# S5, gated linear attention and Mamba mixers with squared-ReLU feed-forward block

A Trainium2 kernel in Tile, and a series of changes to it. Each change is traced through the code, then its result is given.

The kernel runs three token mixers over 1024 tokens plus 16 meta tokens, projects their outputs with `w_out`, and applies a layer norm, a squared-ReLU feed-forward and a second layer norm. The operands of the `w_out` product and of the feed-forward are split by `split` into a high and a low float32r part, and `mm3` sums three products of them in PSUM. Part of the feed-forward is a Strassen-type scheme of seven products, whose operands pass through rotating pools (`slots` for weight pairs, "raw" for loaded blocks, "ar" for activations) and through `T_d` in DRAM, which stores row differences. Work is written as lists of small units that are called in a chosen order. Tile derives the semaphores from the accesses in code order, and a tile waits at its first write until a slot of its tag has been released.

## The inputs

The reference program's inputs, by name, type and shape:

~~~text
x: float32 [1, 1024, 1024]
meta_tokens: float32 [16, 1024]
w_in: float32 [1, 1024, 3078]
hgrn_lb_logits: float32 [1, 384]
hgrn_norm_w: float32 [1, 64]
m2_conv_w: float32 [1, 4, 896]
m2_conv_b: float32 [1, 896]
m2_dt_bias: float32 [1, 6]
m2_a_log: float32 [1, 6]
m2_d: float32 [1, 6]
m2_norm_w: float32 [1, 384]
s5_a_re: float32 [1, 16, 64]
s5_a_im: float32 [1, 16, 64]
s5_log_dt: float32 [1, 16]
s5_b_re: float32 [1, 16, 64, 16]
s5_b_im: float32 [1, 16, 64, 16]
s5_c_re: float32 [1, 16, 16, 64]
s5_c_im: float32 [1, 16, 16, 64]
s5_d: float32 [1, 256]
s5_glu_w: float32 [1, 256, 256]
s5_glu_b: float32 [1, 256]
w_out: float32 [1, 1024, 1024]
ln1_g: float32 [1, 1024]
ln1_b: float32 [1, 1024]
w_mlp_in: float32 [1, 1024, 4096]
w_mlp_out: float32 [1, 4096, 1024]
ln2_g: float32 [1, 1024]
ln2_b: float32 [1, 1024]
~~~

## The kernel

This version passes the check below. Parts that the changes do not touch are left out, as marked.

~~~python
from contextlib import ExitStack
import concourse.bass as bass
import concourse.tile as tile
from concourse import mybir
from concourse._compat import with_exitstack
F32 = mybir.dt.float32
F32R = mybir.dt.float32r
I32 = mybir.dt.int32
AF = mybir.ActivationFunctionType
ALU = mybir.AluOpType
AX = mybir.AxisListType
PSUM = bass.MemoryType.PSUM
DRAM = bass.MemoryType.DRAM
D = 1024
SEQ = 1024
META = 16
NPRE = 4
T = SEQ + META
KD = D // 128
DFF = 4096
ALPHA = 2.0 ** 0.25
LN_EPS = 1e-5
RMS_EPS = 1e-6
S5_MAX_RE = -1e-4
NCH = SEQ // 128
SL = 8
SJ = T // SL
MAGIC = 1.5 * 2.0 ** 23
TWO_PI = 6.283185307179586
GELU_C = 0.7978845608028654
_PACK = [("convw", 28), ("convb", 7), ("lbl", 3), ("hnw", 1), ("s5d", 2), ("glub", 2),
         ("are", 8), ("aim", 8), ("ldt", 8), ("bre", 128), ("bim", 128), ("cre", 128), ("cim", 128),
         ("dtb", 6), ("alog", 6), ("md", 6), ("mnw", 384)]
POFF = {}
# ... lines 35 to 38 left out
NPACK = _o
HALF = SEQ // 2
# ... lines 41 to 54 left out
def tile_trunk(ctx, tc, xT, x_tok, w_vdt, w_ch, w_out, w_mi, w_mo, glu_w, pack, kconst,
               ln_gb, out, dbg=None):
    nc = tc.nc
    V, S, G, PE = nc.vector, nc.scalar, nc.gpsimd, nc.tensor
    dbg = dbg or {}
    def dump(name, ap):
        if name in dbg:
            nc.sync.dma_start(out=dbg[name], in_=ap)
    def tt(e, out, a, b, op):
        e.tensor_tensor(out=out, in0=a, in1=b, op=op)
    def mul(e, out, a, b):
        e.tensor_tensor(out=out, in0=a, in1=b, op=ALU.mult)
    def add(e, out, a, b):
        e.tensor_tensor(out=out, in0=a, in1=b, op=ALU.add)
    def sub(e, out, a, b):
        e.tensor_tensor(out=out, in0=a, in1=b, op=ALU.subtract)
    def stt(out, a, s, b, op0, op1):
        V.scalar_tensor_tensor(out=out, in0=a, scalar=s, in1=b, op0=op0, op1=op1)
    def ts(e, out, a, s1, s2=None, op0=ALU.mult, op1=None):
        if s2 is None:
            e.tensor_scalar(out=out, in0=a, scalar1=s1, scalar2=None, op0=op0)
        else:
            e.tensor_scalar(out=out, in0=a, scalar1=s1, scalar2=s2, op0=op0, op1=op1)
    def split(hi, lo, src, e=V):
        S.copy(hi, src)
        sub(e, lo, src, hi.bitcast(F32))
    def scale(out, src, col):
        S.activation(out=out, in_=src, func=AF.Identity, scale=col)
    def mm3(out, wh, wl, xh, xl, start, stop, **kw):
        PE.matmul(out, wh, xh, start=start, stop=False, **kw)
        PE.matmul(out, wh, xl, start=False, stop=False, **kw)
        PE.matmul(out, wl, xh, start=False, stop=stop, **kw)
    const = ctx.enter_context(tc.tile_pool(name="const", bufs=1))
    small = ctx.enter_context(tc.tile_pool(name="small", bufs=2))
    dram = ctx.enter_context(tc.tile_pool(name="dram", bufs=1, space=DRAM))
    sgp = ctx.enter_context(tc.tile_pool(name="sig", bufs=3, side="right"))
    cmx = ExitStack()
    cm = cmx.enter_context(tc.tile_pool(name="cm", bufs=1, side="right"))
    pk = cm.tile([128, NPACK], F32, name="pk")
    ident = const.tile([128, 128], F32, name="ident")
    kc = cm.tile([128, 706], F32, name="kc")
# ... lines 96 to 107 left out
    def rsqrt(out, x, n):
        i = small.tile([128, 8], F32, tag="rs_i", name="rs_i")
        h = small.tile([128, 8], F32, tag="rs_h", name="rs_h")
        t = small.tile([128, 8], F32, tag="rs_t", name="rs_t")
# ... lines 112 to 122 left out
    eps = const.tile([128, 2], F32, name="eps")
    V.memset(eps[:, 0:1], LN_EPS)
    V.memset(eps[:, 1:2], RMS_EPS)
    def rsqrt_log(out, x, n, scale, e):
        h = small.tile([128, 8], F32, tag="rs_h", name="rs_h")
        t = small.tile([128, 8], F32, tag="rs_t", name="rs_t")
        y = small.tile([128, 8], F32, tag="rs_i", name="rs_y")
# ... lines 130 to 140 left out
    rings = [lambda: wpool.tile([128, 512], F32, tag="raw", name="raw")]
    def load_raw(src):
        rings.append(rings.pop(0))
        raw = rings[-1]()
        nc.sync.dma_start(out=raw, in_=src)
        return raw
    def load_h(src, dst=None):
        return split_w(load_raw(src), dst)
    def split_w(raw, dst=None):
        if dst is None:
            slots.append(slots.pop(0))
            pool = slots[-1]
            hi = pool.tile([128, 512], F32R, tag="hi", name="hi")
            lo = pool.tile([128, 512], F32R, tag="lo", name="lo")
# ... lines 155 to 157 left out
        return hi, lo
    def load_w(src):
        return [load_h(src[:, 512 * j:512 * j + 512]) for j in range(2)]
    def kslices(w):
        return [[p.rearrange("p (k m) -> p k m", k=4)[:, k] for p in h] for h in w for k in range(4)]
    wpool = ctx.enter_context(tc.tile_pool(name="w", bufs=4))
    slots += [wpool] * 4
    def stage():
        return sgp.tile([128, 512], F32, tag="sig", name="sig")
# ... lines 167 to 169 left out
    for nm, n in (("x1", HALF), ("x0", H0)):
        xpool = xs_ctx.enter_context(tc.tile_pool(name=nm, bufs=1))
        xs.insert(0, [xpool.tile([128, KD, n], F32R, name=nm + p) for p in "hl"])
    def xcols(k, c0, n):
        half, o = (0, 0) if c0 < H0 else (1, H0)
        return [p[:, k, c0 - o:c0 - o + n] for p in xs[half]]
    hg = ExitStack()
    hpool = hg.enter_context(tc.tile_pool(name="hg", bufs=1, side="right", reuse_waits="tile"))
    NH = NCH // 2
    vt = [hpool.tile([128, 384], F32, name=f"v{t}") for t in range(NH + 1)]
    v_d = dram.tile([NH, 128, 384], F32, name="v_d")
    zf_d = dram.tile([128, 3, HALF], F32, name="zf_d")
    kf_d = dram.tile([128, 3, HALF], F32, name="kf_d")
    qr_d = dram.tile([128, 3, HALF], F32, name="qr_d")
    mb_small = cm.tile([128, 9, 6], F32, name="dtraw")
    G.memset(mb_small, 0.0)
    def tok(t):
        return (0, META) if t == 0 else (META + 128 * (t - 1), 128)
    stgx = ExitStack()
    stg = stgx.enter_context(tc.tile_pool(name="stg", bufs=1))
    s5 = ExitStack()
    spool = s5.enter_context(tc.tile_pool(name="s5", bufs=1))
    st0 = ExitStack()
    wv = st0.enter_context(tc.tile_pool(name="wv", bufs=1, side="right"))
    wvh = wv.tile([128, KD, 390], F32R, name="wvh")
    wvl = wv.tile([128, KD, 390], F32R, name="wvl")
    ps0 = st0.enter_context(tc.tile_pool(name="ps0", bufs=8, space=PSUM))
    pv = {t: ps0.tile([128, 512], F32, tag="pv", name="pv") for t in range(1, 9)}
    for k in range(KD):
        wr = wv.tile([128, 390], F32, tag="wvr", name="wvr", bufs=2)
        nc.sync.dma_start(out=wr, in_=w_vdt[:, k, :])
        xr = wv.tile([128, T], F32, tag="xr", name="xr", bufs=2)
# ... lines 202 to 222 left out
    p0 = ps0.tile([128, 512], F32, tag="pv", name="pv")
# ... lines 224 to 228 left out
    zq = hg.enter_context(tc.tile_pool(name="zq", bufs=1, side="right", reuse_waits="tile"))
    zf = zq.tile([128, 3, META + HALF], F32, name="zf")
    kf = zq.tile([128, 3, META + HALF], F32, name="kf")
    qr = zq.tile([128, 3, HALF], F32, name="qr")
    psM = ctx.enter_context(tc.tile_pool(name="psM", bufs=1, space=PSUM, reuse_waits="tile"))
    psG = ctx.enter_context(tc.tile_pool(name="psG", bufs=3, space=PSUM, reuse_waits="tile"))
    def pg():
        return psG.tile([128, 512], F32, tag="g", name="pg")
    def pm(tag, bufs):
        return psM.tile([128, 512], F32, tag=tag, name="pm_" + tag, bufs=bufs)
    def p_sc():
        return pm("sc", 2)
    def p_tr():
        return pm("tr", 1)
    def p_o():
        return pm("o", 2)
# ... lines 245 to 251 left out
    u_d = dram.tile([2, 128, SL, SJ], F32, name="u_d")
    y_d = dram.tile([2, 128, SL, SJ], F32, name="y_d")
    mixA_d = dram.tile([128, 3, SEQ], F32, name="mixA_d")
    mixC_d = dram.tile([128, 2, SEQ], F32, name="mixC_d")
    def exp_small(out, x):
        k = spool.tile([128, 8], F32, name="ex_k", tag="ex_k")
        r = spool.tile([128, 8], F32, name="ex_r", tag="ex_r")
# ... lines 259 to 270 left out
    def s5_params():
        n8 = lambda nm: spool.tile([128, 8], F32, name=nm)
# ... lines 273 to 328 left out
    def bc(a, shape, axes):
        for ax in axes:
            a = a.unsqueeze(ax)
        return a.to_broadcast(shape)
    S5T = {}
    def s5_small():
        cs, sn, mag, lr, li, sre, sim = s5_params()
        tmp = [spool.tile([128, 128], F32, name=f"cts{i}") for i in range(2)]
        sh = [128, 8, 16]
        bbr = spool.tile(sh, F32, name="bbr")
        bbi = spool.tile(sh, F32, name="bbi")
        cmul(V, bbr, bbi, bc(sre, sh, [2]), bc(sim, sh, [2]), pc("bre", 8), pc("bim", 8), [8, 16], tmp)
        pwr = spool.tile([128, 8, 9], F32, name="pwr")
        pwi = spool.tile([128, 8, 9], F32, name="pwi")
# ... lines 343 to 351 left out
        e8 = [spool.tile([128, 8, 1], F32, name=f"e8{i}") for i in range(6)]
# ... lines 353 to 357 left out
        rho = spool.tile([128, 8], F32, name="rho")
# ... lines 359 to 361 left out
        ncr = spool.tile([128, 8, 16], F32, name="ncr")
        ts(V, ncr, pc("cre", 8), -1.0)
        S5T.update(bbr=bbr, bbi=bbi, pwr=pwr, pwi=pwi, e8=a, rho=rho, ncr=ncr)
    def s5_tables(ct):
        i4 = slice(4 * ct, 4 * ct + 4)
        tg = [spool.tile([128, 576], F32, tag=f"ctg{i}", name=f"ctg{i}") for i in range(2)]
        er = spool.tile([128, 4, SJ + 1], F32, tag="er", name="er")
        ei = spool.tile([128, 4, SJ + 1], F32, tag="ei", name="ei")
# ... lines 370 to 382 left out
        wt = spool.tile([128, 2, 4, 8, 16], F32, tag="bufA", name="wt")
# ... lines 384 to 386 left out
        cpr = spool.tile(sh5, F32, tag="cpr", name="cpr")
        cpn = spool.tile(sh5, F32, tag="cpn", name="cpn")
# ... lines 389 to 392 left out
    def s5_weights(ct, K):
        wt, cpr, cpn = K["wt"], K["cpr"], K["cpn"]
        W = spool.tile([128, 4, 2, 128], F32, tag="W5", name="W5")
# ... lines 396 to 402 left out
        Tz = spool.tile([128, 8, 128], F32, tag="Tz", name="Tz")
        for g2 in range(2):
            KS = spool.tile([16, 4, 240], F32, tag="bufC", name="KS")
# ... lines 406 to 418 left out
    def s5_in(ct):
        U = sp2.tile([128, 8, SJ], F32, tag="U5", name="U5")
# ... lines 421 to 424 left out
    def s5_half(ct, K, U):
        W, er, ei = K["W"], K["er"], K["ei"]
        ta = spool.tile([128, 2, 4, SJ], F32, tag="bufA", name="ta5")
        tb = spool.tile([128, 2, 4, SJ], F32, tag="bufC", name="tb5")
# ... lines 429 to 446 left out
        X = ta
        V.memset(X[:, :, :, 0:1], 0.0)
        n = SJ - 1
        tg = [spool.tile([128, 576], F32, tag=f"ctg{i}", name=f"ctg{i}") for i in range(2)]
        cmul(V, X[:, 0, :, 1:SJ], X[:, 1, :, 1:SJ], z[:, 0, :, 0:n], z[:, 1, :, 0:n],
             er[:, :, 1:SJ], ei[:, :, 1:SJ], [4, n], tg)
        Y = spool.tile([128, 8, SJ], F32, tag="bufC", name="Y5")
# ... lines 454 to 466 left out
        y = sp2.tile([128, T], F32, name=f"g2{ct}")
        p = sp2.tile([128, T], F32, tag="uch", name="gp")
# ... lines 469 to 478 left out
    def s5_glu(g2):
        gw = sp2.tile([128, 2, 256], F32, name="gw")
        nc.sync.dma_start(out=gw, in_=glu_w)
        for co in range(2):
            mc = spool.tile([128, SEQ], F32, tag="bufC", name="mc")
            for tb in range(2):
# ... lines 485 to 490 left out
                sg = sp2.tile([128, 512], F32, tag="glus", name="glus")
# ... lines 492 to 495 left out
            dump(f"mixC{co}", mc)
    def ev_to(dst):
        def f(ps, c0, n):
            S.copy(dst[:, c0:c0 + n], ps)
        return f
    lb = cm.tile([128, 3], F32, name="lb")
    oml = cm.tile([128, 3], F32, name="oml")
    def hg_bounds():
        lbl = pc("lbl")
        mx = cm.tile([128, 3], F32, name="lbmx")
        ex = cm.tile([128, 3], F32, name="lbex")
        rc = cm.tile([128, 3], F32, name="lbrc")
# ... lines 508 to 515 left out
        def f(ps, c0, n):
            near = c0 < META + HALF
            a = zf[:, ct, c0:c0 + n] if near else stage()
            k = kf[:, ct, c0:c0 + n] if near else stage()
            S.activation(out=a, in_=ps, func=AF.Sigmoid)
            S.activation(out=k, in_=ps, func=AF.Sigmoid, scale=-1.0)
            S.activation(out=a, in_=a, func=AF.Identity, scale=oml[:, ct:ct + 1], bias=lb[:, ct:ct + 1])
            if not near:
                nc.sync.dma_start(out=zf_d[:, ct], in_=a)
                nc.sync.dma_start(out=kf_d[:, ct], in_=k)
        return f
    def ev_q(ct):
        def f(ps, c0, n):
            sg = stage()
            S.activation(out=sg, in_=ps, func=AF.Sigmoid)
            if c0 < META + HALF:
                mul(V, qr[:, ct], sg, ps)
            else:
                mul(V, sg, sg, ps)
                nc.sync.dma_start(out=qr_d[:, ct], in_=sg)
        return f
    def ev_u(uch):
        def f(ps, c0, n):
            j0, nj = c0 // SL, n // SL
            S.copy(uch[:, :, j0:j0 + nj], ps.rearrange("p (j s) -> p s j", s=SL))
        return f
    xb_d = dram.tile([128, 7, T], F32, name="xb_d")
    convw, convb = pc("convw", 7), pc("convb")
    def proj_xbc(ct):
        raw = stg.tile([128, T + 3], F32, tag="craw", name="craw", bufs=2)
        V.memset(raw[:, 0:3], 0.0)
        gemm_ch(14 + ct, TB3, ev_to(raw[:, 3:T + 3]))
        cv = stg.tile([128, T], F32, tag="cv", name="cv", bufs=2)
# ... lines 549 to 555 left out
    sp2 = s5.enter_context(tc.tile_pool(name="s5b", bufs=1, reuse_waits="tile"))
    hg_bounds()
    def proj_u(ct):
        uch = sp2.tile([128, SL, SJ], F32, tag="uch", name="uch")
        gemm_ch(ct, TB3, ev_u(uch))
        nc.sync.dma_start(out=u_d[ct], in_=uch)
    proj_u(0)
    U = s5_in(0)
# ... lines 564 to 570 left out
    U = s5_in(1)
# ... lines 572 to 583 left out
    mb = mbx.enter_context(tc.tile_pool(name="mb", bufs=1, side="right", reuse_waits="tile"))
    St = cm.tile([128, 3, 64], F32, name="St")
    HB = []
    hwp = [None]
    def hg_buffers(n):
        wk = ExitStack()
        hw = wk.enter_context(tc.tile_pool(name=f"hw{n}", bufs=1, side="right", reuse_waits="tile"))
        hwp[0] = hw
        HB.clear()
        for i in range(n):
            hb = dict(A=hw.tile([128, 3, 2, 128], F32, name=f"A{i}"), B=hw.tile([128, 3, 128], F32, name=f"B{i}"),
                      QK=hw.tile([128, 3, 128], F32, name=f"QK{i}"), P=hw.tile([128, 6, 128], F32, name=f"P{i}"),
                      F={h: hw.tile([128, 3, 128 // h], F32, name=f"F{h}_{i}") for h in (2, 4, 8, 16, 32, 64, 128)})
# ... lines 597 to 599 left out
            HB.append(hb)
        return wk
    def hw_tile(shape, tag, bufs=1):
        return hwp[0].tile(shape, F32, tag=tag, name=tag, bufs=bufs)
    hms = slice(0, 64), slice(64, 128)
    def hg_gates(hb, c0, n):
        hb["F"][1] = zf[:, :, c0:c0 + n]
        for ct in range(3):
            scale(hb["B"][:, ct, :n], kf[:, ct, c0:c0 + n], oml[:, ct:ct + 1])
    def hg_decay(hb, h, n, with_a):
        nb = n // (2 * h)
        F = hb["F"][h][:, :, :n // h].rearrange("p c (b two) -> p c b two", two=2)
        Bv = hb["B"][:, :, :n].rearrange("p c (b two l) -> p c b two l", two=2, l=h)
        if with_a:
            for hh in range(2):
                Av = hb["A"][hms[hh], :, hh, :n].rearrange("p c (b two l) -> p c b two l", two=2, l=h)[:, :, :, 1, :]
                mul(V, Av, Av, F[hms[hh], :, :, 0:1].to_broadcast([64, 3, nb, h]))
        mul(V, Bv[:, :, :, 0, :], Bv[:, :, :, 0, :], F[:, :, :, 1:2].to_broadcast([128, 3, nb, h]))
        mul(V, hb["F"][2 * h][:, :, :nb], F[:, :, :, 0], F[:, :, :, 1])
    def hg_keys(hb, n):
        ps = p_tr()
        for ct in range(3):
            PE.transpose(ps[0:n, ct * 128:ct * 128 + 128], hb["B"][:, ct, 0:n], ident)
        kd = hw_tile([128, 384], "kd")
        S.copy(kd[0:n], ps[0:n, 0:384])
        return kd
    def hg_state_mm(kd, v, n):
        ps = p_tr()
        for ct in range(3):
            for hh in range(2):
                h = 2 * ct + hh
                PE.matmul(ps[hms[hh], ct * 64:ct * 64 + 64], kd[0:n, h * 64:h * 64 + 64], v[0:n, h * 64:h * 64 + 64],
                          start=True, stop=True, skip_group_check=True)
        return ps[:, 0:192].rearrange("p (c v) -> p c v", c=3)
    def hg_meta():
# ... lines 635 to 639 left out
        ps = hg_state_mm(kd, vt[0], META)
        V.tensor_copy(St, ps)
    def hg_prep(c):
        hb = HB[c % len(HB)]
        c0 = 128 * (c % NH)
        hg_gates(hb, META + c0, 128)
        q = qr[:, :, c0:c0 + 128]
        for hh in range(2):
            mul(V, hb["A"][hms[hh], :, hh, :], q[hms[hh]], hb["F"][1][hms[hh]])
        mul(V, hb["QK"], q, hb["B"])
    def hg_level(c, h):
        hb = HB[c % len(HB)]
        nbc = 64 // h
        ps = p_sc()
        for ct in range(3):
            Av = hb["A"][:, ct].rearrange("p g (b two l) -> p g b two l", two=2, l=h)[:, :, :, 1, :]
            PE.matmul(ps[:, ct * 128:ct * 128 + 128].rearrange("p (g b l) -> p g b l", g=2, l=h),
                      hb["B"][:, ct, :], Av, start=True, stop=True, skip_group_check=True)
        src = ps[:, 0:384].rearrange("p (h b l) -> p h b l", h=6, l=h)
        dst = hb["P"].rearrange("p h (b two l) -> p h b two l", two=2, l=h)[:, :, :, 1, :]
        if h >= 32:
            for b in range(nbc):
                rows = slice(2 * h * b, 2 * h * b + h)
                S.copy(dst[rows, :, b], src[rows, :, b])
        else:
            lv = h.bit_length() - 1
            m = km[:, lv * 64:lv * 64 + 64].unsqueeze(1).to_broadcast([128, 6, 64])
            V.copy_predicated(dst, m.rearrange("p h (b l) -> p h b l", l=h), src)
        hg_decay(hb, h, 128, True)
    def hg_out(c):
        hb = HB[c % len(HB)]
        v = vt[1 + c % NH]
        po = p_o()
        for ct in range(3):
            PE.matmul(po[:, 384 + 2 * ct:386 + 2 * ct], hb["QK"][:, ct], ind2, start=(ct == 0), stop=False,
                      skip_group_check=True)
        for h in range(6):
            o = po[:, h * 64:h * 64 + 64]
            PE.matmul(o, hb["P"][:, h, :], v[:, h * 64:h * 64 + 64], start=False, stop=False, skip_group_check=True)
            PE.matmul(o, hb["A"][:, h // 2, h % 2, :], St[:, h // 2, :], start=False, stop=(h == 5),
                      skip_group_check=True)
        kd = hg_keys(hb, 128)
        ps = hg_state_mm(kd, v, 128)
        for ct in range(3):
            stt(St[:, ct], St[:, ct], hb["F"][128][:, ct, 0:1], ps[:, ct], ALU.mult, ALU.add)
        dg = small.tile([128, 6], F32, tag="dg", name="dg")
        S.copy(dg, po[:, 384:390])
        o = hw_tile([128, 6, 64], "o")
        for h in range(6):
            scale(o[:, h], v[:, h * 64:h * 64 + 64], dg[:, h:h + 1])
        add(V, o, o, po[:, 0:384].rearrange("p (h v) -> p h v", h=6))
        return o
    def hg_norm(c, o):
# ... lines 693 to 696 left out
        ms = small.tile([128, 6], F32, tag="ms", name="ms")
        rs = small.tile([128, 6], F32, tag="rs", name="rs")
# ... lines 699 to 713 left out
    sg_d = dram.tile([128, 3, SEQ], F32, name="sg_d")
    sz_d = dram.tile([128, 3, SEQ], F32, name="sz_d")
    hnw = pc("hnw")
    def ev_silu(dst, w):
        def f(ps, c0, n):
            sg = stage()
            S.activation(out=sg[:, :n], in_=ps, func=AF.Sigmoid)
            stt(sg[:, :n], sg[:, :n], w, ps, ALU.mult, ALU.mult)
            nc.sync.dma_start(out=dst[:, c0 - META:c0 - META + n], in_=sg[:, :n])
# ... lines 723 to 740 left out
    mixB_d = dram.tile([128, 3, SEQ], F32, name="mixB_d")
    f48 = lambda nm: cm.tile([128, 54], F32, name=nm)
    m54 = {}
    def mb_dt():
# ... lines 745 to 759 left out
        ae = cm.tile([128, 6], F32, name="ae")
# ... lines 761 to 775 left out
        dg = mb.tile([128, 3, 128], F32, name="diagD")
# ... lines 777 to 779 left out
    S2 = cm.tile([128, 6, 64], F32, name="S2")
    def col(nm, c):
        return m54[nm][:, 6 * c:6 * c + 6]
    def mb_keys(xb, c, n):
# ... lines 784 to 788 left out
        bt = mb.tile([128, 256], F32, tag="bt", name="bt")
        S.copy(bt[0:n], p2[0:n, 0:256])
        xd = mb.tile([128, 6, 64], F32, tag="xd", name="xd")
        xe = mb.tile([128, 6, 64], F32, tag="xe", name="xe")
# ... lines 793 to 805 left out
    def mb_meta():
        xb = mb.tile([128, 7, 128], F32, tag="xb", name="xb", bufs=2)
# ... lines 808 to 810 left out
    MS = {}
    def mb_load(c):
        c0 = META + 128 * c
        xb = mb.tile([128, 7, 128], F32, tag="xb", name="xb", bufs=2)
        nc.sync.dma_start(out=xb, in_=xb_d[:, :, c0:c0 + 128])
        MS[c] = dict(xb=xb)
    def mb_scores(c):
        m = MS[c]
        xb = m["xb"]
        L = mb.tile([128, 6, 128], F32, tag="L", name="L")
        for g in range(2):
            hs = slice(3 * g, 3 * g + 3)
            gd = mb.tile([128, 3, 128], F32, tag="gd", name="gd", bufs=2)
# ... lines 824 to 833 left out
        sc = mb.tile([128, 2, 128], F32, tag="scm", name="scm")
# ... lines 835 to 839 left out
    def mb_out(c):
        m = MS[c]
        xb, L = m["xb"], m["L"]
        xd, xe, bt = m["keys"]
        py, pf = p_o(), p_tr()
        for j in range(3):
            PE.matmul(py[:, j * 128:j * 128 + 128], xb[:, j, :], m54["diag"][:, j, :], start=(j == 0), stop=False,
                      skip_group_check=True)
        for h in range(6):
            PE.matmul(py[:, h * 64:h * 64 + 64], L[:, h, :], xd[:, h, :], start=False, stop=(h == 5),
                      skip_group_check=True)
        for g in range(2):
            PE.matmul(pf[:, g * 192:g * 192 + 192], xb[:, 5 + g, :],
                      S2[:, 3 * g:3 * g + 3].rearrange("p h v -> p (h v)"), start=(g == 0), stop=(g == 1),
                      skip_group_check=True)
        sh6 = [128, 6, 64]
        y = mb.tile(sh6, F32, tag="y", name="y", bufs=3)
# ... lines 857 to 862 left out
    def mb_norm(c):
        m = MS[c]
        yf = m["y"].rearrange("p h v -> p (h v)")
        sz = mb.tile([128, 3, 128], F32, tag="sz", name="sz")
# ... lines 867 to 871 left out
        sq = mb.tile([128, 384], F32, tag="sqm", name="sqm")
        ms = small.tile([128, 2], F32, tag="msm", name="msm")
        rs = small.tile([128, 2], F32, tag="rsm", name="rsm")
# ... lines 875 to 893 left out
    def mamba(c):
        return [lambda: mb_load(c), lambda: mb_scores(c), lambda: mb_out(c), lambda: mb_norm(c), lambda: mb_final(c)]
    POS = [0, 1, 2, 4, 5, 6, 3, 7]
    def hk(half, j, k):
        p = h1[half][j]
        return p[k // 2][:, k % 2] if k < 4 else p[2][:, k - 4]
    def mix_in(half, k):
        src_d, o = ((mixA_d, 0), (mixB_d, 3), (mixC_d, 6))[k // 3]
        raw = load_raw(src_d[:, k - o, HALF * half:HALF * half + HALF])
        split(hk(half, 0, POS[k]), hk(half, 1, POS[k]), raw)
    def accumulate(t, dh, lhs, w, first, c0=0, nc_=512):
        cs = slice(512 * dh + c0, 512 * dh + c0 + nc_)
        ps = p_o()[:, 0:nc_]
# ... lines 907 to 911 left out
        else:
            add(V, acc[t][:, cs], acc[t][:, cs], ps)
    def wout_units(half, ks, first, t_outer=False, load=True):
        us = []
        wd = {}
        def one(t, dh):
            if dh not in wd:
                wd[dh] = []
                for k in ks:
                    if load and dh == 0:
                        mix_in(half, k)
                    wd[dh].append(load_h(w_out[k][:, 512 * dh:512 * dh + 512]))
            if first and dh == 0:
                nc.sync.dma_start(out=acc[t], in_=x_tok[t * 128:(t + 1) * 128, :])
            tk = slice((t % NH) * 128, (t % NH) * 128 + 128)
            accumulate(t, dh, [(hk(half, 0, POS[k])[:, tk], hk(half, 1, POS[k])[:, tk]) for k in ks], wd[dh], first)
        ts_ = range(NH * half, NH * half + NH)
        order = [(t, dh) for t in ts_ for dh in range(2)] if t_outer else [(t, dh) for dh in range(2) for t in ts_]
        return [lambda t=t, dh=dh: one(t, dh) for t, dh in order]
    def part_stats(x, st, j, n=512):
        V.bn_stats(out=st[:, j], in_=x[:, n * j:n * j + n])
    def layer_norm(x, st=None, nv=768, vs=None):
        if st is None:
            st = small.tile([128, 2, 6], F32, tag="bst", name="bst")
            for j in range(2):
                part_stats(x, st, j)
        mv = small.tile([128, 2], F32, tag="mv", name="mv")
        V.bn_aggr(out=mv, in_=st.rearrange("p a b -> p (a b)"))
        rs = small.tile([128, 1], F32, tag="lrs", name="lrs")
        rsqrt_log(rs, mv[:, 1:2], 1, 1.0, 0)
        nm = small.tile([128, 1], F32, tag="lnm", name="lnm")
# ... lines 943 to 952 left out
    def load_gb(j0):
        for j in range(2):
            nc.sync.dma_start(out=gb[:, j], in_=ln_gb[j0 + j:j0 + j + 1, :].to_broadcast([128, D]))
    b_d = [dram.tile([128, KD, HALF], F32, name=f"b_d{h}") for h in range(2)]
    def h1_transpose(t):
        half, tt_ = t // 4, t % 4
        for q in range(2):
            ps = p_sc()
            for j in range(4):
                k = 4 * q + j
                PE.transpose(ps[:, j * 128:j * 128 + 128], acc[t][:, k * 128:k * 128 + 128], ident)
            pv4 = ps.rearrange("p (k t) -> p k t", k=4)
            cs = slice(tt_ * 128, tt_ * 128 + 128)
            for p, k0, n in (((0, 0, 2), (1, 2, 2)), ((2, 0, 4),))[q]:
                split(h1[half][0][p][:, :, cs], h1[half][1][p][:, :, cs], pv4[:, k0:k0 + n])
            sg = stage()
            S.copy(sg, ps)
            nc.sync.dma_start(out=b_d[half][:, 4 * q:4 * q + 4, cs], in_=sg.rearrange("p (k t) -> p k t", k=4))
    NF = 4
    NP = DFF // 128 // NF
    seen = set()
    def ff_tiles(half):
        ffp[half].append(ffp[half].pop(0))
        p = ffp[half][-1]
        return (p.tile([128, 512], F32R, tag="fh", name="fh"), p.tile([128, 512], F32R, tag="fl", name="fl"))
# ... lines 978 to 985 left out
    def relu2(r, ps):
        S.activation(out=r, in_=ps, func=AF.Relu)
        S.activation(out=r, in_=r, func=AF.Square)
    def down(fs, wd, t, dh, *part):
        tk = slice((t % NH) * 128, (t % NH) * 128 + 128)
        accumulate(t, dh, [(f[0][:, tk], f[1][:, tk]) for f in fs], wd, (t, dh) not in seen, *part)
        seen.add((t, dh))
    def up_units(p, halves, fs, blk=HALF):
        us = []
        ws = {}
        def one(j, half, c0, n):
            if j not in ws:
                ws[j] = kslices(load_w(w_mi[p * NF + j]))
            if c0 == 0:
                fs[half][j] = ff_tiles(half)
            up(ws[j], fs[half][j], half, c0, n)
        for j0 in range(0, NF, 2):
            for half in halves:
                for c0 in range(0, HALF, blk):
                    for j in (j0, j0 + 1):
                        us.append(lambda j=j, half=half, c0=c0: one(j, half, c0, blk))
        return us
    def down_units(p, halves, fs, last=()):
        us = []
        wd = {}
        def one(t, dh):
            if dh not in wd:
                wd[dh] = [load_h(w_mo[p * NF + j][:, 512 * dh:512 * dh + 512]) for j in range(NF)]
            down([fs[t // 4][j] for j in range(NF)], wd[dh], t, dh)
        ts_ = [t for h in halves for t in range(4 * h, 4 * h + 4)]
        if last and len(halves) == 1:
            for t in ts_:
                us += [lambda t=t: one(t, 0), lambda t=t: one(t, 1), lambda t=t: finish(t)]
        else:
            for dh in range(2):
                for t in ts_:
                    us.append(lambda t=t, dh=dh: one(t, dh))
                    if dh == 1 and t // 4 in last:
                        us.append(lambda t=t: finish(t))
        return us
    def piece(p, halves, last=(), blk=HALF):
        fs = {h: [None] * NF for h in halves}
        return up_units(p, halves, fs, blk) + down_units(p, halves, fs, last)
    T_d = {n: dram.tile([128, 2, 4, HALF], F32, name=f"T_d{n}") for n in (1, 3, 4)}
    strm = {}
    def stream(n):
        strm[n] = h1_tiles(h1p, "h1a", range(2))
        for i in range(2):
            for j in range(2):
                nc.sync.dma_start(out=strm[n][j][i].bitcast(F32), in_=T_d[n][:, j, 2 * i:2 * i + 2])
    def row_sums(t2h, t2l, pool):
        def away(n, k, x):
            o = [pool.tile([128, 512], F32R, tag=g, name=g) for g in ("fh", "fl")]
            split(*o, x)
            for j in range(2):
                nc.sync.dma_start(out=T_d[n][:, j, k], in_=o[j].bitcast(F32))
        def fetch(half, k):
            b = arp.tile([128, 512], F32, tag="ar", name="ar")
            nc.sync.dma_start(out=b, in_=b_d[half][:, k])
            return b
        b, t1, t2 = [], [], []
        def fetch3(k):
            b.append((fetch(0, k + 4), fetch(0, k)))
        def third(k):
            sub(V, b[k][1], b[k][0], b[k][1])
            away(3, k, b[k][1])
        def first(k):
            t1.append(fetch(0, k))
            b11 = arp.tile([128, 512], F32, tag="tw", name="b11", bufs=2)
            nc.sync.dma_start(out=b11, in_=b_d[1][:, k])
            sub(V, t1[k], t1[k], b11)
            away(1, k, t1[k])
        def second(k):
            t2.append(fetch(0, k + 4))
            sub(V, t2[k], t2[k], t1[k])
            split(t2h[k], t2l[0][:, k], t2[k])
        def fourth(k):
            sub(V, t2[k], load_raw(b_d[1][:, k + 4]), t2[k])
            away(4, k, t2[k])
        def units(f):
            return [lambda k=k: f(k) for k in range(4)]
        return units(fetch3) + units(third), units(first) + [lambda: stream(1)] + units(second), units(fourth)
    def up_strassen(js, A, t2, again, ahead, beside):
        us = []
        W, S1, ps = {}, {}, {}
        ij = range(2)
        def raw(f, i, kh):
            return load_raw(w_mi[js[2 * f + i]][:, 512 * kh:512 * kh + 512])
        def rows(n):
            if n == "2":
                return [[t2[0][k], t2[1][:, k]] for k in range(4)]
            if n in "134":
                return [[strm[int(n)][j][k // 2][:, k % 2] for j in range(2)] for k in range(4)]
            half, k0 = {"11": (1, 0), "21": (1, 4), "22": (0, 4)}[n]
            return [[hk(half, j, k0 + k) for j in range(2)] for k in range(4)]
# ... lines 1081 to 1085 left out
        def tile_(f, half, i):
            A[js[2 * f + i], half] = a = arp.tile([128, 512], F32, tag="ar", name="ar")
            return a
        bank = {}
        def go(key, w, n, start, after):
            def f(i):
                if start:
                    bank[key, i] = {"a": pg, "b": (pg, p_tr)[i], "c": p_sc}[key]()
                ps[i] = bank[key, i]
                prod(i, w, n, start)
                after(i, ps[i])
            return [lambda i=i: f(i) for i in ij]
        def w5():
            W["s1"] = []
            for i in ij:
                S1[i] = arp.tile([128, 512], F32, tag="tw", name="tw", bufs=2)
# ... lines 1102 to 1110 left out
        def w6():
            for i in ij:
                W["s2"].append(split_w(S1[i]))
        def w7():
            for i in ij:
                r = W["r11", i]
                sub(V, r, r, raw(1, i, 0))
                W["s3"].append(split_w(r))
        def w2():
            W["12"], W["s4"] = [], []
            for i in ij:
# ... lines 1122 to 1128 left out
        def w4():
            W["22"] = [split_w(raw(1, i, 1)) for i in ij]
        def keep(f, half):
            return lambda i, p: S.copy(tile_(f, half, i), p)
        def total(f, half):
            def g(i, p):
                a = A[js[2 * f + i], half]
                add(V, a, a, p)
                relu2(a, a)
            return g
        us += [w5] + go("c", "s1", "1", True, keep(1, 0)) + [lambda: stream(3)] + beside[:2]
        us += [w1] + go("a", "11", "11", True, keep(0, 1)) + beside[2:]
        us += [w6] + go("a", "s2", "2", False, keep(0, 0))
        us += [w7] + go("a", "s3", "3", False, total(1, 0)) + [lambda: stream(4)]
        us += [w2] + go("b", "12", "21", True, total(0, 1))
        us += [w3] + go("c", "s4", "22", False, total(0, 0))
        us += ahead + [w4] + go("a", "22", "4", False, lambda i, p: relu2(tile_(1, 1, i), p))
        if again:
            us.append(lambda: stream(1))
        return us
    def strassen_units(fs, ts_, keep, b_op, sums=None, again=False, beside=()):
# ... lines 1150 to 1154 left out
        def a_(i, f, tb):
            t0 = ts_[tb][0]
            c0 = 128 * (t0 % NH)
            return A[fs[f][i], t0 // NH][:, c0:c0 + n]
        def up_one(j, half):
            if j not in ws:
                ws[j] = kslices(load_w(w_mi[j]))
            ps = pg()
            w = ws[j]
            for k in range(KD):
                mm3(ps, w[k][0], w[k][1], hk(half, 0, k), hk(half, 1, k), k == 0, k == KD - 1)
            A[j, half] = arp.tile([128, 512], F32, tag="ar", name="ar")
            relu2(A[j, half], ps)
# ... lines 1168 to 1175 left out
        def op_tiles():
            stq.append(stq.pop(0))
            return [stq[-1].tile([128, 512], F32R, tag=g, name=g) for g in ("fh", "fl")]
        def op(tiles):
            res = wide(op_tiles)
            for o, x in zip(res, tiles):
                split(*o, x)
            return res
        def rows(i, f, dh):
            return load_raw(w_mo[fs[f][i]][:, 512 * dh:512 * dh + 512])
        def w_op(name, raw):
            O[name] = [split_w(raw(i), d) for i, d in zip(ij, b_op(name))]
        def prod(name, ps, t, start=True):
            tk = slice(128 * t, 128 * t + 128)
            for i, a, b in zip(ij, O["a" + name], O["b" + name]):
                mm3(ps, a[0][:, tk], a[1][:, tk], b[0], b[1], start and i == 0, i == m - 1, skip_group_check=True)
# ... lines 1192 to 1204 left out
        def prep2():
            O["a2"] = op([a_(i, 1, 0) for i in ij])
        def ahead2():
            w_op("b2", lambda i: rows(i, 1, 0))
        def prep5():
# ... lines 1210 to 1213 left out
        def ahead5():
            def t1(i):
                T[i] = arp.tile([128, 512], F32, tag="tw", name="tw", bufs=m) if keep else tw[i]
# ... lines 1217 to 1219 left out
        def prep3():
            U = raws["U"]
            for i in ij:
                sub(V, U[i], U[i], a_(i, 0, 0))
                sub(V, a_(i, 1, 0), a_(i, 1, 0), U[i])
            O["a3"] = op([a_(i, 1, 0) for i in ij])
            w_op("b3", r22)
        def prep1():
            O["a1"] = op([a_(i, 0, 0) for i in ij])
            if keep:
                ahead1()
        def ahead1():
            w_op("b1", lambda i: rows(i, 0, 0))
        def prep6():
            O["a6"] = op(raws["U"])
            def t2(i):
                sub(V, T[i], r22(i), T[i])
                return T[i]
            w_op("b6", t2)
# ... lines 1239 to 1249 left out
            def t4(i):
                sub(V, T[i], rows(i, 1, 0), T[i])
                return T[i]
            w_op("b4", t4)
        def one2(t):
            ps = pg()
            prod("2", ps, t)
            into(ts_[0][t], 0, ps)
        def one5(t):
            bank["c", t] = pg()
            prod("5", bank["c", t], t)
            into(ts_[1][t], 1, bank["c", t])
        def one3(t):
            prod("3", bank["c", t], t, False)
            into(ts_[0][t], 1, bank["c", t])
        def one1(t):
            bank[t] = p_sc() if t % 2 == 0 else p_o()
            prod("1", bank[t], t)
            into(ts_[0][t], 0, bank[t])
        def more(name, t, tb, dh):
            prod(name, bank[t], t, False)
            into(ts_[tb][t], dh, bank[t])
# ... lines 1272 to 1275 left out
        else:
            for j0 in range(0, len(js), 2):
                for half in halves:
                    us += [lambda j=j, half=half: up_one(j, half) for j in js[j0:j0 + 2]]
            us[-2:] = [ahead1, us[-2], ahead2, us[-1]]
        nts = range(nt)
        ones = [prep1] + [lambda t=t: one1(t) for t in nts]
        if not keep:
            us += ones + [ahead5]
        us.append(prep2)
        us += [lambda t=t: one2(t) for t in nts]
        us += [prep5, lambda: one5(0), prep3]
        for t in nts[1:]:
            us += [lambda t=t: one5(t), lambda t=t: one3(t - 1)]
        us.append(lambda: one3(nt - 1))
        if keep:
            us += ones
        for prep, name, tb, dh in ((prep6, "6", 0, 1), (prep7, "7", 1, 1), (prep4, "4", 1, 0)):
            us.append(prep)
            us += [lambda t=t, name=name, tb=tb, dh=dh: more(name, t, tb, dh) for t in nts]
        return us
    def run(*streams):
        n = max(len(x) for x in streams)
        pos = [0] * len(streams)
        for i in range(1, n + 1):
            for j, x in enumerate(streams):
                while pos[j] < len(x) * i // n:
                    x[pos[j]]()
                    pos[j] += 1
    def finish(t):
        layer_norm(acc[t])
        nc.sync.dma_start(out=out[t * 128:(t + 1) * 128, :], in_=acc[t])
    def norm1(t):
        layer_norm(acc[t], None, D)
        dump(f"h1_{t}", acc[t])
# ... lines 1311 to 1326 left out
    ffp = [[ctx.enter_context(tc.tile_pool(name="ff", bufs=4, reuse_waits="tile"))], None]
    gbp = ctx.enter_context(tc.tile_pool(name="gb", bufs=1, reuse_waits="tile"))
    gb = gbp.tile([128, 2, D], F32, tag="gb", name="gb")
    w2 = [ctx.enter_context(tc.tile_pool(name="w2", bufs=2, reuse_waits="tile"))] * 2
    h1p = ctx.enter_context(tc.tile_pool(name="h1a", bufs=1, reuse_waits="tile"))
    def h1_tiles(pool, name, only=None):
        return [[pool.tile([128, (2, 2, 4)[i], 512], F32R, tag=f"{name}{j}{i}", name=f"{name}{j}{i}")
                 for i in (range(3) if only is None else only)] for j in range(2)]
    h1 = [h1_tiles(h1p, "h1a"), None]
    accp = ctx.enter_context(tc.tile_pool(name="acc", bufs=1, reuse_waits="tile"))
    acc = [accp.tile([128, D], F32, name=f"acc{t}") for t in h0]
    slots += [ctx.enter_context(tc.tile_pool(name="w3", bufs=2, reuse_waits="tile"))] * 2 + w2
# ... lines 1339 to 1363 left out
    h1q = ctx.enter_context(tc.tile_pool(name="h1b", bufs=1, side="right", reuse_waits="tile"))
    h1[1] = h1_tiles(h1q, "h1b")
    acc += [h1q.tile([128, D], F32, name=f"acc{t}") for t in h1_]
    ffp[1] = [ctx.enter_context(tc.tile_pool(name="ff2", bufs=2, side="right", reuse_waits="tile"))] * 2
    stq = [ffp[0][0], ffp[0][0], ffp[1][0]]
    arx = ExitStack()
    arp = arx.enter_context(tc.tile_pool(name="ar", bufs=8, side="right", reuse_waits="tile"))
    t2h = [arp.tile([128, 512], F32R, tag="t2h", name="t2h", bufs=4) for k in range(4)]
    ff2 = ffp[1][0]
    t2l = []
    sums = row_sums(t2h, t2l, ff2)
    run(wout_units(1, (6, 7, 0, 1, 2, 3, 4, 5), True), sums[0])
    run(sum([[lambda t=t: norm1(t), lambda t=t: h1_transpose(t)] for t in h1_], []), pre[cut:])
    t2l.append(gbp.tile([128, 4, 512], F32R, tag="gb", name="t2l"))
    t2l = t2l[0]
    ffp[1] = [ffp[0][0]]
    order, p0 = iter("u u f u f u f f d d s n d n d n d n d d d".split()), piece(0, [1])
    for c in order:
        (p0 if c in "ud" else sums[1]).pop(0)()
    for p in range(NPRE, NP):
        js = list(range(NF * p, NF * p + NF))
        for f in strassen_units((js[:2], js[2:]), (list(h0), list(h1_)), True, lambda name: [None] * 2, (t2h, t2l), p < NP - 1,
                                sums[2] if p == NPRE else ()):
            f()
    gb = gbp.tile([128, 2, D], F32, tag="gb", name="gb2")
    load_gb(2)
    rings_t2 = lambda: arp.tile([128, 512], F32, tag="t2h", name="raw", bufs=4)
    rings.append(rings_t2)
    tw = sum([[x[:, 0], x[:, 1]] for x in [h1p.tile([128, 2, 512], F32, tag=f"h1a0{i}", name="tw4") for i in range(2)]], [])
    b4 = [h1p.tile([128, 4, 512], F32R, tag=f"h1a{j}2", name="b4") for j in range(2)]
    us = strassen_units((list(range(NF, 2 * NF)), list(range(2 * NF, 3 * NF))), ([4, 5], [6, 7]), False,
                        lambda name: [[x[:, j] for x in b4] for j in range(4)] if name in ("b1", "b3", "b7") else [None] * 4)
    run(us, [lambda t=t: finish(t) for t in h0])
    rings[:] = [f for f in rings if f is not rings_t2]
    arx.close()
    ffp[1] = [ff2] * 2 + [ctx.enter_context(tc.tile_pool(name="ff3", bufs=2, side="right", reuse_waits="tile"))] * 2
    slots += [ctx.enter_context(tc.tile_pool(name="w4", bufs=2, side="right", reuse_waits="tile"))] * 2
    fs = {1: [None] * NF}
    for f in up_units(NPRE - 1, [1], fs):
        f()
# ... lines 1404 to 1407 left out
    stp = ctx.enter_context(tc.tile_pool(name="stat", bufs=1, side="right", reuse_waits="tile"))
    st = stp.tile([128, NH, 4, 6], F32, name="stat")
# ... lines 1410 to 1420 left out
def _layout(inputs):
# ... lines 1422 to 1436 left out
    glu = c(f["s5_glu_w"][0].reshape(2, 128, 256).transpose(1, 0, 2))
    def rows(a):
        return np.broadcast_to(a.reshape(1, -1), (128, a.size))
    def st(a):
        return a.reshape(8, 128, -1).transpose(1, 0, 2).reshape(128, -1)
# ... lines 1442 to 1472 left out
def kernel(**inputs):
# ... lines 1474 to 1477 left out
    aps = {k: nc.dram_tensor(k, a.shape, mybir.dt.from_np(a.dtype), kind="ExternalInput").ap()
           for k, a in arrays.items()}
    out = nc.dram_tensor("out", (SEQ, D), F32, kind="ExternalOutput").ap()
# ... lines 1481 to 1485 left out
~~~

## The check

Each version is built for the chip and then run in the instruction-level simulator with its race detector on. The run must end, and the outputs must be finite and agree with the reference within bounds. A version can fail by a data race (a PSUM bank conflict among them), a semaphore race, a deadlock, NaN or inf, wrong values, a read of memory that it has not written, or a refusal by the build. The simulator fills memory that was never written with NaN and refuses most reads of bytes that still belong to an earlier tile. Tile gives a tile its slot at its first write; tiles of one tag take their slots in the order in which the code first writes them, while other ready work may be reordered; a deadlock over slots is found when the kernel is built.

## Change 1, to the kernel above

~~~diff
--- before.py
+++ after.py
@@ -1277,11 +1277,11 @@
             for j0 in range(0, len(js), 2):
                 for half in halves:
                     us += [lambda j=j, half=half: up_one(j, half) for j in js[j0:j0 + 2]]
-            us[-2:] = [ahead1, us[-2], ahead2, us[-1]]
+            us[-3:] = [ahead1, us[-3], ahead2, us[-2], ahead5, us[-1]]
         nts = range(nt)
         ones = [prep1] + [lambda t=t: one1(t) for t in nts]
         if not keep:
-            us += ones + [ahead5]
+            us += ones
         us.append(prep2)
         us += [lambda t=t: one2(t) for t in nts]
         us += [prep5, lambda: one5(0), prep3]
~~~

The change moves `ahead5` from after the `one1` units to just before the last `up_one`, with `ahead1` and `ahead2` also one unit apart. Two things are to be checked: whether the `slots` pairs for b2, b5 and the last `up_one` weights can be freed without waiting on work that needs those weights, and whether `tw` keeps the values `ahead5` writes until `prep6` reads them.

Counted from the head of `slots`, eight turns repeat: four pairs of `wpool`, two of `w3`, two of `w2`. The first six `up_one` units take two pairs each, turns 1 to 12, and `ahead1` takes none because b1 lies in `b4`. b2 takes turns 13 to 16, which are both pairs of `w3` and both of `w2`. The seventh `up_one` takes 17 and 18, b5 takes 19 to 22, and the last `up_one` takes 23 and 24. Turns 21 to 24 come back to the four pairs of b2.

The last `up_one` so needs both `w2` pairs, which hold b2 for i = 2 and i = 3. The pair of i = 3 is released after the `one2` products, which multiply it by `a_(3, 1, 0)`, the block of `A` for j = 11. That block is written by the last `up_one` itself.

`tw` is safe: `T[i]` has its own slice until `t2` in `prep6` reads it. The weights of j = 11 wait for `one2`, and `one2` waits for j = 11, so the build finds a deadlock.

Verdict: it deadlocks.

Result: the version deadlocked.

~~~text
DeadlockException: Deadlock detected!
Tile hi_11248 (needed by I-11250, InstTensorCopy from kernel.py::79) is waiting for a slot of tag 'hi' (without tag= or offset=, a tile's tag is its name) of pool 'w3' (bufs=2); all of that tag's slots are held by hi_11141, hi_11147.
Tile hi_11263 (needed by I-11265, InstTensorCopy from kernel.py::79) is waiting for a slot of tag 'hi' (without tag= or offset=, a tile's tag is its name) of pool 'w2' (bufs=2); all of that tag's slots are held by hi_11153, hi_11159.
Tile fh_11511 (needed by I-11515, InstTensorCopy from kernel.py::79) is waiting for a slot of tag 'fh' (without tag= or offset=, a tile's tag is its name) of pool 'ff' (bufs=4); all of that tag's slots are held by fh_11341, fh_11409, fh_11411, fh_11445.
[cut]
~~~

## Change 2, to the kernel above

~~~diff
--- before.py
+++ after.py
@@ -592,16 +592,21 @@
         HB.clear()
         for i in range(n):
             hb = dict(A=hw.tile([128, 3, 2, 128], F32, name=f"A{i}"), B=hw.tile([128, 3, 128], F32, name=f"B{i}"),
-                      QK=hw.tile([128, 3, 128], F32, name=f"QK{i}"), P=hw.tile([128, 6, 128], F32, name=f"P{i}"),
+                      QK=hw.tile([128, 3, 128], F32, name=f"QK{i}"), P=hw.tile([128, 6, 64], F32, name=f"P{i}"),
+                      v0=hw.tile([128, 384], F32, name=f"v0_{i}"), Py=hw.tile([128, 6, 64], F32, name=f"Py{i}"),
                       F={h: hw.tile([128, 3, 128 // h], F32, name=f"F{h}_{i}") for h in (2, 4, 8, 16, 32, 64, 128)})
             G.memset(hb["A"][0:64, :, 1, :], 0.0)
             G.memset(hb["A"][64:128, :, 0, :], 0.0)
             G.memset(hb["P"], 0.0)
+            G.memset(hb["v0"][64:128], 0.0)
             HB.append(hb)
         return wk
     def hw_tile(shape, tag, bufs=1):
         return hwp[0].tile(shape, F32, tag=tag, name=tag, bufs=bufs)
     hms = slice(0, 64), slice(64, 128)
+    km2 = cm.tile([128, 5, 32], I32, name="km2")
+    for x in range(2):
+        G.tensor_copy(km2[hms[x]], km.rearrange("p (a b) -> p a b", a=5)[hms[x], :, 32 * x:32 * x + 32])
     def hg_gates(hb, c0, n):
         hb["F"][1] = zf[:, :, c0:c0 + n]
         for ct in range(3):
@@ -643,28 +648,34 @@
         hb = HB[c % len(HB)]
         c0 = 128 * (c % NH)
         hg_gates(hb, META + c0, 128)
+        S.copy(hb["v0"][0:64], vt[1 + c % NH][0:64])
         q = qr[:, :, c0:c0 + 128]
         for hh in range(2):
             mul(V, hb["A"][hms[hh], :, hh, :], q[hms[hh]], hb["F"][1][hms[hh]])
         mul(V, hb["QK"], q, hb["B"])
     def hg_level(c, h):
         hb = HB[c % len(HB)]
-        nbc = 64 // h
         ps = p_sc()
-        for ct in range(3):
-            Av = hb["A"][:, ct].rearrange("p g (b two l) -> p g b two l", two=2, l=h)[:, :, :, 1, :]
-            PE.matmul(ps[:, ct * 128:ct * 128 + 128].rearrange("p (g b l) -> p g b l", g=2, l=h),
-                      hb["B"][:, ct, :], Av, start=True, stop=True, skip_group_check=True)
-        src = ps[:, 0:384].rearrange("p (h b l) -> p h b l", h=6, l=h)
-        dst = hb["P"].rearrange("p h (b two l) -> p h b two l", two=2, l=h)[:, :, :, 1, :]
-        if h >= 32:
-            for b in range(nbc):
-                rows = slice(2 * h * b, 2 * h * b + h)
-                S.copy(dst[rows, :, b], src[rows, :, b])
+        if h == 64:
+            for ct in range(3):
+                PE.matmul(ps[0:64, ct * 128:ct * 128 + 128].rearrange("p (g l) -> p g l", g=2),
+                          hb["B"][:, ct, 0:64], hb["A"][:, ct, :, 64:128], start=True, stop=True, skip_group_check=True)
+            S.copy(hb["Py"][0:64], ps[0:64, 0:384].rearrange("p (h l) -> p h l", h=6))
         else:
-            lv = h.bit_length() - 1
-            m = km[:, lv * 64:lv * 64 + 64].unsqueeze(1).to_broadcast([128, 6, 64])
-            V.copy_predicated(dst, m.rearrange("p h (b l) -> p h b l", l=h), src)
+            for ct in range(3):
+                for x in range(2):
+                    Av = hb["A"][:, ct, :, hms[x]].rearrange("p g (b two l) -> p g b two l", two=2, l=h)[:, :, :, 1, :]
+                    PE.matmul(ps[hms[x], ct * 64:ct * 64 + 64].rearrange("p (g b l) -> p g b l", g=2, l=h),
+                              hb["B"][:, ct, hms[x]], Av, start=True, stop=True, skip_group_check=True)
+            src = ps[:, 0:192].rearrange("p (h b l) -> p h b l", h=6, l=h)
+            dst = hb["P"].rearrange("p h (b two l) -> p h b two l", two=2, l=h)[:, :, :, 1, :]
+            if h == 32:
+                S.copy(hb["Py"][64:128], hb["P"][64:128])
+                S.copy(dst[0:32, :, 0], src[0:32, :, 0])
+                S.copy(hb["Py"][64:96, :, 32:64], src[64:96, :, 0])
+            else:
+                m = km2[:, h.bit_length() - 1].unsqueeze(1).to_broadcast([128, 6, 32])
+                V.copy_predicated(dst, m.rearrange("p h (b l) -> p h b l", l=h), src)
         hg_decay(hb, h, 128, True)
     def hg_out(c):
         hb = HB[c % len(HB)]
@@ -674,10 +685,12 @@
             PE.matmul(po[:, 384 + 2 * ct:386 + 2 * ct], hb["QK"][:, ct], ind2, start=(ct == 0), stop=False,
                       skip_group_check=True)
         for h in range(6):
-            o = po[:, h * 64:h * 64 + 64]
-            PE.matmul(o, hb["P"][:, h, :], v[:, h * 64:h * 64 + 64], start=False, stop=False, skip_group_check=True)
-            PE.matmul(o, hb["A"][:, h // 2, h % 2, :], St[:, h // 2, :], start=False, stop=(h == 5),
-                      skip_group_check=True)
+            vs = slice(h * 64, h * 64 + 64)
+            PE.matmul(po[hms[0], vs], hb["P"][:, h, :], hb["v0"][:, vs], start=False, stop=False, skip_group_check=True)
+            PE.matmul(po[hms[1], vs], hb["Py"][:, h, :], v[:, vs], start=False, stop=False, skip_group_check=True)
+            for x in hms:
+                PE.matmul(po[x, vs], hb["A"][:, h // 2, h % 2, x], St[:, h // 2, :], start=False, stop=(h == 5),
+                          skip_group_check=True)
         kd = hg_keys(hb, 128)
         ps = hg_state_mm(kd, v, 128)
         for ct in range(3):
~~~

The change splits the 128-wide `P` into 64-wide `P` and `Py`, adds the zero-padded `v0`, and computes scores and outputs by 64-partition halves. Two things are to be checked: whether `P` with `v0` and `Py` with `v` count each causal key-query pair exactly once, and whether the half-partition matmuls with `start=False` accumulate onto bits and data that the `QK` matmuls left in `po`.

A key s and a later query t meet at one level h, with s in the first and t in the second half of a block of 2h. `hg_decay` makes `F[2 * h]` from `F[h]`, so levels ascend. Up to h = 16, `km2` holds the `km` columns of each row's own half, and `P` receives keys 0-63 for queries 0-63 and keys 64-127 for queries 64-127. At h = 32, rows 64-127 move to `Py`, then keys 0-31 enter `P` and keys 64-95 enter `Py`. At h = 64, `Py[0:64]` receives keys 0-63 for queries 64-127. Rows 64-127 of `P` meet the zero rows of `v0`, so each pair is summed once.

The `QK` matmul with `ct == 0` starts the bank on 128 partitions. The Trainium skill's PSUM page states that this clears the written-bits of the whole 2 KiB bank in the quadrants written, here all four. Columns 0-383 are clear, so `P` overwrites partitions 0-63 and `Py` 64-127, two whole quadrants each. The `A` matmuls then add where those set the bits.

Verdict: it passes the check.

Result: the version passed the check.

## Change 3, on top of change 2

~~~diff
--- before.py
+++ after.py
@@ -648,7 +648,6 @@
         hb = HB[c % len(HB)]
         c0 = 128 * (c % NH)
         hg_gates(hb, META + c0, 128)
-        S.copy(hb["v0"][0:64], vt[1 + c % NH][0:64])
         q = qr[:, :, c0:c0 + 128]
         for hh in range(2):
             mul(V, hb["A"][hms[hh], :, hh, :], q[hms[hh]], hb["F"][1][hms[hh]])
@@ -859,8 +858,9 @@
             PE.matmul(py[:, j * 128:j * 128 + 128], xb[:, j, :], m54["diag"][:, j, :], start=(j == 0), stop=False,
                       skip_group_check=True)
         for h in range(6):
-            PE.matmul(py[:, h * 64:h * 64 + 64], L[:, h, :], xd[:, h, :], start=False, stop=(h == 5),
-                      skip_group_check=True)
+            for x in hms:
+                PE.matmul(py[x, h * 64:h * 64 + 64], L[:, h, x], xd[:, h, :], start=False, stop=(h == 5),
+                          skip_group_check=True)
         for g in range(2):
             PE.matmul(pf[:, g * 192:g * 192 + 192], xb[:, 5 + g, :],
                       S2[:, 3 * g:3 * g + 3].rearrange("p h v -> p (h v)"), start=(g == 0), stop=(g == 1),
~~~

The change removes the copy of `vt` rows into `hb["v0"]` from `hg_prep` and splits the `L` matmuls of `mb_out` into two 64-partition halves. Two things are to be checked: whether every row of `v0` that `hg_out` reads holds the values for the current chunk, and whether both halves in `py` accumulate onto the `diag` products that opened the bank.

In the version it starts from, two lines write `hb["v0"]`: `G.memset(hb["v0"][64:128], 0.0)` in `hg_buffers`, and `S.copy(hb["v0"][0:64], vt[1 + c % NH][0:64])` in `hg_prep`. The diff removes the second, and the memset covers partitions 64 to 127 only. `hg_out` still issues `PE.matmul(po[hms[0], vs], hb["P"][:, h, :], hb["v0"][:, vs], ...)` for six heads, and its moving operand spans all 128 partitions. At the first chunk, partitions 0 to 63 of `v0` have therefore never been written, and their bytes still belong to whatever tile lay there earlier.

In `mb_out`, the `diag` matmuls cover columns 0 to 383 on 128 partitions. The one with `j == 0` opens the bank, and each sets the bits of its own columns. The halves `py[x, ...]` with `start=False` add onto them in two quadrants each, so this place holds.

The simulator refuses the `v0` read. A chip would be harmed too, since rows 0 to 63 of `P` hold real scores and would weight leftover bytes into queries 0 to 63.

Verdict: it reads memory that it has not written, or goes out of bounds.

Result: the version read memory that it had not written, or went out of bounds.

~~~text
RuntimeError: Attempt to read data for sbuf tensor v0_0_2254 (id: 235) accessed memory that's potentially conflicting with
  - ctg1_1603 (line 450, id: 169)
~~~

## Change 4, to the kernel above

~~~diff
--- before.py
+++ after.py
@@ -1277,7 +1277,7 @@
             for j0 in range(0, len(js), 2):
                 for half in halves:
                     us += [lambda j=j, half=half: up_one(j, half) for j in js[j0:j0 + 2]]
-            us[-2:] = [ahead1, us[-2], ahead2, us[-1]]
+            us[-3:] = [ahead1, us[-3], ahead2, us[-2], ahead5, us[-1]]
         nts = range(nt)
         ones = [prep1] + [lambda t=t: one1(t) for t in nts]
         if not keep:
@@ -1392,7 +1392,7 @@
     tw = sum([[x[:, 0], x[:, 1]] for x in [h1p.tile([128, 2, 512], F32, tag=f"h1a0{i}", name="tw4") for i in range(2)]], [])
     b4 = [h1p.tile([128, 4, 512], F32R, tag=f"h1a{j}2", name="b4") for j in range(2)]
     us = strassen_units((list(range(NF, 2 * NF)), list(range(2 * NF, 3 * NF))), ([4, 5], [6, 7]), False,
-                        lambda name: [[x[:, j] for x in b4] for j in range(4)] if name in ("b1", "b3", "b7") else [None] * 4)
+                        lambda name: [[x[:, j] for x in b4] for j in range(4)] if name in ("b1", "b5", "b6", "b4") else [None] * 4)
     run(us, [lambda t=t: finish(t) for t in h0])
     rings[:] = [f for f in rings if f is not rings_t2]
     arx.close()
~~~

The change issues `ahead5` between the last `up_one` units while keeping its later call, and gives the `b4` pairs to operands b1, b5, b6 and b4. Two things are to be checked: whether `b4` still holds b1 when the `one1` products read it, and whether the `slots` pairs for b2, b3 and b7 can be freed in the order in which they are first written.

`b4` is two tiles of four slices, and `b_op` now returns the same four pairs for "b1", "b5", "b6" and "b4". `ahead1` splits `rows(i, 0, 0)` into them through `w_op("b1", ...)`. The next units are `us[-3], ahead2, us[-2], ahead5, us[-1]`, and `ahead5` builds operand b5 from the blocks of `t1`, whose destination is those same pairs. Only afterwards does `us += ones + [ahead5]` append `prep1` and `one1`. `O["b1"]` is a list of views of `b4`, and Tile keeps code order: b1 written, b5 written over it, then read. `prod("1", ...)` therefore multiplies a1 by b5, without any race. The later call of `ahead5` comes after the `one1` units and writes b5 again.

For `slots`, b2 takes turns 13 to 16 of the eight-turn cycle and the last two `up_one` units take 17 to 20. b3 takes 21 to 24, where `one2` has finished before `prep3`, and b7 takes 25 to 28, behind weights already used. No wait closes on itself.

Product 1 stays in `bank[t]`, and `more` adds products 6, 7 and 4 to it, so token tiles 4 to 7 come out wrong.

Verdict: it gives wrong values.

Result: the version gave wrong values.

~~~text
output 0 (1, 1024, 1024): relative error 4.226e-01 (under 2e-2 is asked for); farthest at (0, 731, 406): 11.966103553771973 for -12.531575202941895
~~~
